# A change to a kernel

A Trainium2 kernel in raw Bass. Each change is traced through the code before it is run; then its result is given, and at the end why.

## The inputs

From the reference program:

~~~python
D_MODEL = 2048
BATCH = 1
SEQ = 512
DEPTH = 2
N_EVEN = (DEPTH + 1) // 2
N_ODD = DEPTH // 2
RWKV_WIDTH = D_MODEL // 2
RWKV_HEAD = 64
RWKV_HEADS = RWKV_WIDTH // RWKV_HEAD
RWKV_LORA = 64
S5_WIDTH = D_MODEL // 2
S5_GROUP = 16
S5_GROUPS = S5_WIDTH // S5_GROUP
S5_STATE = 64
A_IN = 4 * RWKV_WIDTH + 2 * RWKV_LORA
B_IN = 2 * S5_WIDTH
EVEN_IN = A_IN + B_IN
EVEN_MIX = RWKV_WIDTH + S5_WIDTH
MLA_HEADS = 16
QK_NOPE = 128
QK_ROPE = 64
V_HEAD = 128
Q_LORA = 512
KV_LORA = 512
MLA_WIDTH = MLA_HEADS * V_HEAD
ODD_IN = Q_LORA + KV_LORA + QK_ROPE + MLA_WIDTH
ROPE_BASE = 10000.0
Q_BLOCK = 128
NORM_EPS = 1e-6
LNX_EPS = 64e-5
kernel_name = 'hybrid_rwkv7_s5_mla_trunk'
~~~

The reference program's inputs, by name, type and shape:

~~~text
x: float32 [1, 512, 2048]
c: float32 [1, 2048]
positions: int32 [1, 512]
ev_ada_w: float32 [1, 2048, 6144]
ev_ada_b: float32 [1, 6144]
ev_norm_pre: float32 [1, 2048]
ev_norm_post: float32 [1, 2048]
ev_w_in: float32 [1, 2048, 6272]
ev_mu: float32 [1, 4224]
ev_w0: float32 [1, 1024]
ev_w2: float32 [1, 64, 1024]
ev_a0: float32 [1, 1024]
ev_a2: float32 [1, 64, 1024]
ev_k_k: float32 [1, 1024]
ev_k_a: float32 [1, 1024]
ev_r_k: float32 [1, 1024]
ev_lnx_g: float32 [1, 1024]
ev_lnx_b: float32 [1, 1024]
ev_lam_re: float32 [1, 64, 64]
ev_lam_im: float32 [1, 64, 64]
ev_log_dt: float32 [1, 64]
ev_b_re: float32 [1, 64, 64, 16]
ev_b_im: float32 [1, 64, 64, 16]
ev_c_re: float32 [1, 64, 16, 64]
ev_c_im: float32 [1, 64, 16, 64]
ev_d: float32 [1, 1024]
ev_glu_w: float32 [1, 1024, 1024]
ev_glu_b: float32 [1, 1024]
ev_w_out: float32 [1, 2048, 2048]
od_ada_w: float32 [1, 2048, 6144]
od_ada_b: float32 [1, 6144]
od_norm_pre: float32 [1, 2048]
od_norm_post: float32 [1, 2048]
od_w_in: float32 [1, 2048, 3136]
od_q_norm: float32 [1, 512]
od_w_q_up: float32 [1, 512, 3072]
od_kv_norm: float32 [1, 512]
od_w_kv_up: float32 [1, 512, 4096]
od_w_out: float32 [1, 2048, 2048]
~~~

## The kernel

This version passes the check below. Parts that the changes do not touch are left out, as marked.

~~~python
import concourse.bass as bass
from concourse import mybir
from contextlib import ExitStack
import numpy as np
F32 = mybir.dt.float32
F32R = mybir.dt.float32r
ALU = mybir.AluOpType
ACT = mybir.ActivationFunctionType
AX = mybir.AxisListType
P = 128
D = 2048
L = 512
# ... lines 13 to 16 left out
HN = 64
CH = 64
NC = L // CH
LEVELS = 6
DECAY = float(np.exp(-0.5))
# ... lines 22 to 44 left out
VECTORS = (("c", 16), ("mu", 33), ("pre0", 16), ("ab0", 32), ("w0", 8), ("a0", 8),
           ("kk", 8), ("ka", 8), ("rk", 8), ("lnxg", 8), ("lnxb", 8), ("glub", 8),
# ... lines 47 to 51 left out
class Chain:
    def __init__(self, eng, sem):
        self.eng, self.sem, self.base, self.n = eng, sem, 0, 0
# ... lines 55 to 61 left out
    def enter(self, i, per, first=0):
        self.saved, self.per = self.base + self.n, per
        self.base, self.n = i * per + (self.saved - first * per), 0
# ... lines 65 to 86 left out
def rwkv_jobs():
# ... lines 88 to 93 left out
    for u in range(2):
        jobs.add(("bonus", u), "dve")
        for x in "bk":
            for c in range(0, NC, 2):
                jobs.add(("pairs", x, u, c), "dve")
        for x in "bkv":
            for c in range(0, NC, 4):
                jobs.add(("turn", x, u, c), "act")
    for n in range(LEVELS):
        for u in range(2):
            for c in range(0, NC, 4):
                jobs.add(("at", n, u, c), "dve")
        for u in range(2 if n else 0):
            for c in range(0, NC, 4):
# ... lines 108 to 110 left out
    for c in range(NC):
# ... lines 112 to 122 left out
def s5_count(turn, key, among=tuple(S5_JOBS)):
# ... lines 124 to 156 left out
def trunk(nc, A, out):
    ctx = ExitStack()
    with ctx:
# ... lines 160 to 163 left out
        def sb(name, shape, dt=F32):
            size = 4
            for n in shape[1:]:
                size *= n
            here = top[0]
            top[0] += (size + 31) // 32 * 32
            assert top[0] <= start + slab_bytes, (name, top[0] - start - slab_bytes)
            return nc.alloc_sbuf_tensor_at(name, shape, dt, offset=here)
        def sem(name):
            return ctx.enter_context(nc.semaphore(name))
# ... lines 174 to 199 left out
        res = [sb(f"res{s}", [P, 2, L]) for s in range(2)]
        ures = [sb(f"ures{s}", [P, TT, 256]) for s in range(2)]
        assert top[0] <= top1
        keep2 = keep + (D + L) * 4
        top[0] = top1
        post_b = sb("post_b", [P, D])
        acc = sb("acc", [P, 3, D])
        here = top[0]
        ztmp = sb("ztmp", [P, 2, L])
        top[0] = here
        diag1 = acc[:, 2, 0:TT * P].rearrange("p (t q) -> p t q", t=TT)
        ada2 = [sb(f"ada2_{s}", [P, D]) for s in range(2)]
        here = top[0]
        ada1 = [sb(f"ada1_{s}", [P, D]) for s in range(A_SLOTS)]
        top[0] = here
        zh = sb("zh", [P, KT, L], F32R)
        zl = sb("zl", [P, KT, L], F32R)
        top[0] = keep2
        blk1 = sb("blk1", [P, P])
        starts = sb("starts", [P, L])
        tri = sb("tri", [P, 3 * CH])
        corner = sb("corner", [P, LEVELS + 1, P])
        two = lambda name, shape: [sb(f"{name}{u}", shape) for u in range(2)]
        rkv = two("rkv", [P, 3, L])
        lora = two("lora", [P, 2, P])
        rwkv_gate = top[0]
        sg = two("sg", [P, L])
        rate = two("rate", [P, L])
        cum = two("cum", [P, L])
        grow = two("grow", [P, NC, CH + 1])
        bonus = two("bonus", [P, L])
        ra = two("ra", [P, NC, 3 * CH])
        wu = two("wu", [P, 2, P])
# ... lines 233 to 243 stand in the diff
        y_t = [k_t[u][:, 0:4, :].rearrange("p c s -> p (c s)") for u in range(2)]
        top[0] = keep2
        top[0] = keep2 + P * 4
        swap = sb("swap", [P, P])
        sign = sb("sign", [P, 2])
        expo = sb("expo", [P, NP])
        count = sb("count", [P, C8])
        lam = sb("lam", [P, 3, G])
        assert top[0] <= keep2 + (P + L) * 4
        top[0] = keep2 + (P + L) * 4
        bc = sb("bc", [P, 4, G, GP])
        top[0] += rwkv_gate - top[0] - 2 * P * 2 * 4
        d_row = sb("d_row", [GP, G, GP])
        zst = sb("zst", [P, GB, C8])
        assert top[0] == rwkv_gate + 2 * L * 4
        e1 = [sb(f"e1_{n}", [P, G]) for n in range(12)]
        pw_re, pw_im, pt1, pt2 = (sb(n, [P, NP, G]) for n in ("pw_re", "pw_im", "pt1", "pt2"))
        turn8, mag8 = sb("turn8", [P, G]), sb("mag8", [P, G])
        bb = [sb(f"bb{n}", [P, GB, GP]) for n in range(2)]
        t5f = sb("t5f", [P, GB, GP])
        turn5 = sb("turn5", [P, GB, C8])
        turn5_tmp = sb("turn5_tmp", [P, GB, C8])
        wvt = sb("wvt", [P, GB, T8, GP])
        wvt2 = sb("wvt2", [P, GB, T8 + 1, GP])
        ucm = sb("ucm", [C8, T8, P])
        ugm = sb("ugm", [C8, GB, P])
        cosc, sinc, decay8, uc = (two(n, [P, GB, C8]) for n in ("cosc", "sinc", "decay8", "uc"))
        wc = two("wc", [P, GB, (T8 + 1) * GP])
        wv, w3 = two("wv", [P, GB, P]), two("w3", [P, GB, P])
        kpad = [sb(f"kpad{n}", [GP, GB, 2 * P]) for n in range(2)]
        t5a, t5b = sb("t5a", [P, GB, C8]), sb("t5b", [P, GB, C8])
        vin, xst = sb("vin", [P, GB, C8]), sb("xst", [P, GB, C8])
        ycm = sb("ycm", [C8, T8, P])
# ... lines 277 to 302 left out
        qn, qp, key9 = ([sb(f"{n}{a}", [P, L]) for a in range(2)] for n in ("qn", "qp", "key"))
        v9 = sb("v9", [P, TT, 2 * P])
        assert top[0] <= keep + 80 * 1024
        top[0] = keep + 144 * 1024
        pt9 = [sb(f"pt9{n}", [P, L]) for n in range(2)]
        neg_tri = sb("neg_tri", [P, P])
        stat = sum_parts
        aj = attention_jobs()
        mix_tiles = y6[:, :, :].rearrange("p a (b t) -> p (a b) t", t=L)
        ps = [ctx.enter_context(nc.psum_tensor(f"ps{i}", [P, 512], F32)) for i in range(8)]
        def col(name, i, n=1):
            o = COLS[name][0]
            return cols[:, o + i:o + i + n]
        def rcol(name, i, j=0, step=1, rows=slice(0, P)):
            o, n = COLS[name]
            return cols[rows, o:o + n // step * step].rearrange("p (a b) -> p a b", b=step)[:, i, j:j + 1]
        raw_full = [sem(f"raw_full{s}") for s in range(2)]
        hi_ready, lo_ready, piece_used = sem("hi_ready"), sem("lo_ready"), sem("piece_used")
        phase_over = sem("phase_over")
        dve_chain, act_chain = sem("dve_chain"), sem("act_chain")
        cols_in, ident_in, x_in, gb_in, gp1_in = (sem(n) for n in (
            "cols_in", "ident_in", "x_in", "gb_in", "gp1_in"))
        consts_set, csilu_set = sem("consts_set"), sem("csilu_set")
        ada1_full = [sem(f"ada1_full{s}") for s in range(A_SLOTS)]
        ada2_full = [sem(f"ada2_full{s}") for s in range(2)]
        ada1_used, ada2_used = sem("ada1_used"), sem("ada2_used")
        acc_ready, mod_sums, mod_ready = sem("acc_ready"), sem("mod_sums"), sem("mod_ready")
        x_normed, x_turned, z_scaled = sem("x_normed"), sem("x_turned"), sem("z_scaled")
        z_ready, root_done = sem("z_ready"), sem("root_done")
        proj_out = sem("proj_out")
        mixed = sem("mixed")
        res_stored = [sem(f"res_stored{s}") for s in range(2)]
        u_stored = [sem(f"u_stored{s}") for s in range(2)]
# ... lines 336 to 342 stand in the diff
            "norm_root", "bonus_ready", "bonus_in", "operands", "v_blocks", "state_zero"))
        y_out, y_centred, y_squared = sem("y_out"), sem("y_centred"), sem("y_squared")
        y_ready, y_copied, y_normed, y_summed = (sem(n) for n in (
            "y_ready", "y_copied", "y_normed", "y_summed"))
        mix_stored = sem("mix_stored")
        s5_in, d_in, ucm_in, kpad_ready, u_grouped, zeros_set = (sem(n) for n in (
            "s5_in", "d_in", "ucm_in", "kpad_ready", "u_grouped", "zeros_set"))
        s_job, s_act = sem("s_job"), sem("s_act")
        s5_angle, s5_sine, s5_mag = sem("s5_angle"), sem("s5_sine"), sem("s5_mag")
        w_ready, x_ready, w3_in = sem("w_ready"), sem("x_ready"), [sem(f"w3_in{n}") for n in range(2)]
        gy_stored = sem("gy_stored")
        gy_in, sgt_in = ([sem(f"{n}{s}") for s in range(2)] for n in ("gy_in", "sgt_in"))
        gy_split, glu_out, glu_mixed = sem("gy_split"), sem("glu_out"), sem("glu_mixed")
        mix_in, mix_split, out_read, h_in, out_scaled, squares_summed = (sem(n) for n in (
            "mix_in", "mix_split", "out_read", "h_in", "out_scaled", "squares_summed"))
        h_ready, h_stored = sem("h_ready"), sem("h_stored")
        rope_in, angle, rope_sine = sem("rope_in"), sem("angle"), sem("rope_sine")
        in1_read, key_rotated, key_folded = (sem(n) for n in (
            "in1_read", "key_rotated", "key_folded"))
        c_squared, c_summed, c_root, c_hi, c_split = (sem(n) for n in (
            "c_squared", "c_summed", "c_root", "c_hi", "c_split"))
        a_job, a_act, a_dve = sem("a_job"), sem("a_act"), sem("a_dve")
        max_ready, probs_ready, o_ready, o_read = (sem(n) for n in (
            "max_ready", "probs_ready", "o_ready", "o_read"))
        block = ctx.enter_context(nc.Block())
        def load_piece(sp, k, n):
            s = n % 2
            if isinstance(k, int) and k == 0 and n < 2:
                pass
            else:
                sp.wait_ge(hi_ready, k * 2 + (n - 1))
                sp.wait_ge(lo_ready, k * 2 + (n - 1))
            sp.dma_start(raw[s][:, :], A["ws"][k + n // 2, s]).then_inc(raw_full[s], 16)
# ... lines 376 to 401 left out
        def _(sp):
# ... lines 403 to 415 left out
            sp.dma_start(gp[0][:, :], A["rows"][0].partition_broadcast(P)).then_inc(gb_in, 16)
            sp.dma_start(post_b[:, :], A["rows"][1].partition_broadcast(P)).then_inc(gb_in, 16)
            load_piece(sp, 0, 2)
            sp.wait_ge(phase_over, 3)
            sp.dma_start(gp[1][:, :], A["rows"][2].partition_broadcast(P)).then_inc(gp1_in, 16)
# ... lines 421 to 435 left out
            sp.dma_start(post_b[:, :], A["rows"][3].partition_broadcast(P)).then_inc(gb_in, 16)
# ... lines 437 to 443 left out
            def load_pair(k, u):
                sp.dma_start(rkv[u][:, :, :], of_pair[k, u, :, 0:3]).then_inc(pair_in[u], 16)
# ... lines 446 to 499 left out
            for h in range(2):
                half = slice(h * FT // 2, (h + 1) * FT // 2)
# ... lines 502 to 524 left out
                load_piece(sp, k, P_OUT0 + 3)
            store_h(h1_d, 0)
            sp.wait_ge(phase_over, 3 * 5)
            sp.dma_start(pos[:, :], A["pos"].partition_broadcast(P)).then_inc(rope_in, 16)
            sp.dma_start(rope_c[:, :], A["rope_c"]).then_inc(rope_in, 16)
            sp.dma_start(fold[:, :], A["fold"]).then_inc(rope_in, 16)
            sp.dma_start(neg_tri[:, :], A["neg_tri"]).then_inc(rope_in, 16)
            load_piece(sp, 0, P_IN1 + 2)
            with sp.Fori(0, 12) as k:
                load_piece(sp, k, P_IN1 + 3)
                load_piece(sp, k, P_IN1 + 4)
            with sp.Fori(0, 8) as k:
                load_piece(sp, k, P_UP + 2)
                load_piece(sp, k, P_UP + 3)
            for first, end in ((0, 2), (2, 7)):
                with sp.Fori(first, end) as k:
                    load_piece(sp, k, P_OUT1 + 2)
                    load_piece(sp, k, P_OUT1 + 3)
                if first == 0:
                    sp.wait_ge(mix_split, 2 * KT)
                    sp.dma_start(x6[:, :, :], h1_d.rearrange("(a p) d -> p a d", p=P)).then_inc(h_in, 16)
            store_h(out[0], 1)
            sp.wait_ge(h_stored, 32 * TT)
        @block.gpsimd
        def _(pool):
            pool.memset(ones[:, :], 1.0).then_inc(consts_set, 1)
            with pool.Fori(0, P_GLU // 2) as k:
                split_lo(pool, k, 0)
                split_lo(pool, k, 1)
            split_lo(pool, P_GLU // 2, 0)
            pool.wait_ge(phase_over, 6)
            for b in (v_d, b_d, k_d):
                for u in range(2):
                    pool.memset(b[u][:, :, :], 0.0).then_inc(blocks_zero, 1)
# ... lines 559 to 564 stand in the diff
                    pool.wait_ge(y_summed, k * 2 + (u + 1))
                    pool.wait_ge(sg_in[u], k * 16 + 16)
                    pool.tensor_tensor(sg[u][:, :], y_t[u], sg[u][:, :], ALU.mult).then_inc(y_ready, 1)
            pool.wait_ge(phase_over, 3 * 3)
            for zeros in (kpad[0][:, :, :], kpad[1][:, :, :], xst[:, :, 0:1]):
                pool.memset(zeros, 0.0).then_inc(zeros_set, 1)
            split_lo(pool, P_GLU // 2, 1)
            with pool.Fori(P_GLU // 2 + 1, N_PIECES // 2) as k:
                split_lo(pool, k, 0)
                split_lo(pool, k, 1)
        @block.scalar
        def _(act):
            ch = Chain(act, act_chain)
            act.wait_ge(cols_in, 16)
            act.activation(csilu[:, :], col("c", 0, 16), ACT.Silu).then_inc(csilu_set, 1)
            def norm_stage(layer, xt, ztmp, squares):
                if layer == 0:
                    act.wait_ge(x_in, 16)
                for t in range(TT):
                    if layer == 1:
                        act.wait_ge(h_ready, t + 1)
                    ch(act.activation(squares[t], xt[:, t, :], ACT.Square, accum_out=small[:, t:t + 1]))
                ch.wait()
                act.activation(small[:, 4:8], small[:, 0:4], ACT.Sqrt, bias=EPS,
                               scale=1.0 / D).then_inc(root_done, 1)
                if layer == 0:
                    split_hi(act, 0, 0)
                act.wait_ge(mod_ready, 3 * layer + 1)
                for k in range(KT):
                    act.wait_ge(x_turned, KT * layer + k + 1)
                    if k >= 2:
                        act.wait_ge(z_ready, KT * layer + k - 1)
                    act.activation(ztmp[:, k % 2, :], ps[2 + k % 2][:, :], ACT.Identity,
                                   bias=modc[layer][:, k:k + 1],
                                   scale=modc[layer][:, 16 + k:17 + k]).then_inc(z_scaled, 1)
# ... lines 600 to 622 left out
            with act.Fori(0, 6) as k:
                ch.enter(k, 2)
# ... lines 625 to 628 left out
            with act.Fori(6, 8) as k:
                ch.enter(k, 4, 6)
# ... lines 631 to 649 left out
            for k in range(8, 10):
                for u in range(2):
                    u_group(k, u, k == 8)
            for k in range(10, 12):
                for u in range(2):
                    if k * 4 + 2 * u + 4 < P_GLU:
                        split_hi(act, k * 2, 2 * u + 3)
                        split_hi(act, k * 2, 2 * u + 4)
                    act.wait_ge(piece_used, k * 4 + (2 * u + 3))
                    act.wait_ge(res_stored[u], 16 * (k - 2))
                    ch(act.activation(res[u][:, 0, :], ps[2 * u][:, :], ACT.Silu))
                    act.activation(res[u][:, 1, :], ps[2 * u + 1][:, :], ACT.Silu).then_inc(proj_out, 1)
                    ch.wait()
                    act.wait_ge(proj_out, k * 2 + (u + 3))
                    act.dma_start(sgate_d[(k - 10) * 2 + u].rearrange("j p t -> p j t"),
                                  res[u][:, :, :]).then_inc(res_stored[u], 16)
            over(act, 2)
            act.wait_ge(blocks_zero, 6)
            act.sem_inc(r_act, 1)
            with act.Fori(0, FT // 2) as k:
                ch.enter(k, 2)
                def job(key):
                    act.wait_ge(r_job, k * len(rj.jobs) + rj.number(key))
                    return ps[rj.bank(key)]
                for u in range(2):
                    act.wait_ge(pair_in[u], k * 32 + 32)
                    act.activation(sq[u][:, :], rkv[u][:, 1, :], ACT.Square,
                                   scale=rcol("kk", k, u, 2)).then_inc(key_squared, 1)
                for u in range(2):
                    b = job(("decay", u))
                    act.activation(cum[u][:, :], b[:, :], ACT.Sigmoid,
                                   bias=rcol("w0", k, u, 2)).then_inc(r_act, 1)
                    b = job(("rate", u))
# ... lines 683 to 702 stand in the diff
                        for c in range(0, NC, 4):
                            b = job(("turn", x, u, c))
                            act.activation(to[u][:, c:c + 4, :].rearrange("p c s -> p (c s)"),
                                           b[:, :], ACT.Copy).then_inc(r_act, 1)
                for u in range(2):
                    act.wait_ge(r_dve, k * rj.total("dve") + (1 + rj.copies(("bonus", u))))
                    act.activation(bonus[u][:, :], bonus[u][:, :], ACT.Identity,
                                   bias=rcol("lnxb", k, u, 2)).then_inc(bonus_ready, 1)
                for c in range(NC):
                    for n, x in enumerate("wu"):
                        for u in range(2):
                            b = job((x, c, u))
                            act.activation(wu[u][:, n, :], b[:, 0:P], ACT.Copy).then_inc(r_act, 1)
                for u in range(2):
                    act.wait_ge(y_centred, k * 2 + (u + 1))
                    act.activation(sq[u][:, :], y_t[u], ACT.Square).then_inc(y_squared, 1)
                for u in range(2):
                    b = job(("var", u))
                    act.activation(root[u][:, :], b[:, :], ACT.Sqrt, bias=LNX_EPS,
                                   scale=1.0 / HN).then_inc(r_act, 1)
                ch.leave(FT // 2)
            over(act, 3)
            act.wait_ge(y_ready, FT + 2)
            act.wait_ge(s5_in, 16 * 6)
            act.activation(e1[0][:, :], lam[:, 2, :], ACT.Exp).then_inc(s5_mag, 1)
            act.wait_ge(s5_angle, 1)
            act.activation(e1[3][:, :], e1[1][:, :], ACT.Exp).then_inc(s5_mag, 1)
            act.activation(pt1[:, :, :], pw_re[:, :, :], ACT.Exp).then_inc(s5_mag, 1)
            act.activation(mag8[:, :], mag8[:, :], ACT.Exp).then_inc(s5_mag, 1)
            act.activation(e1[4][:, :], e1[2][:, :], ACT.Sin, scale=SAFE_TURN).then_inc(s5_sine, 1)
            act.activation(e1[5][:, :], e1[2][:, :], ACT.Sin, scale=SAFE_TURN / 2).then_inc(s5_sine, 1)
            act.activation(pt2[:, :, :], pw_im[:, :, :], ACT.Sin, scale=SAFE_TURN / 2).then_inc(s5_sine, 1)
            act.wait_ge(s5_sine, 3)
            act.activation(pw_im[:, :, :], pw_im[:, :, :], ACT.Sin, scale=SAFE_TURN).then_inc(s5_sine, 1)
# ... lines 737 to 744 left out
            def sines(k, n):
                act.wait_ge(s5_angle, k * 2 + (n + 2))
                ch(act.activation(cosc[n][:, :, :], turn5[:, :, :], ACT.Sin, scale=SAFE_TURN / 2))
                act.activation(sinc[n][:, :, :], turn5[:, :, :], ACT.Sin, scale=SAFE_TURN)\
# ... lines 749 to 785 left out
            def act_turn(turn, b, f, g):
                if not isinstance(turn, int) and turn[1] == 0:
                    ch.enter(turn[0], 2, 1)
# ... lines 789 to 817 left out
            def out_stage(layer):
# ... lines 819 to 823 left out
                with act.Fori(0, turns) as k:
                    ch.enter(k, 6)
# ... lines 826 to 832 left out
                act.activation(small[:, 4:8], small[:, 0:4], ACT.Sqrt, bias=EPS,
                               scale=1.0 / D).then_inc(root_done, 1)
# ... lines 835 to 841 left out
            act.activation(r2[:, :], r1[:, :], ACT.Sin, scale=SAFE_TURN / 2).then_inc(rope_sine, 1)
            act.wait_ge(rope_sine, 1)
            act.activation(r1[:, :], r1[:, :], ACT.Sin, scale=SAFE_TURN).then_inc(rope_sine, 1)
# ... lines 845 to 850 left out
            with act.Fori(0, 2) as k:
                ch.enter(k, 2)
# ... lines 853 to 856 left out
            for first, end in ((0, 2), (2, 4)):
                with act.Fori(first, end) as k:
                    ch.enter(k, 2, first)
# ... lines 860 to 863 left out
                if first == 0:
                    act.wait_ge(c_summed, 1)
                    for n, to in enumerate((ktmp, rms_kv)):
                        act.activation(to[:, :], ps[4 + n][:, :], ACT.Sqrt, bias=EPS,
                                       scale=1.0 / 512).then_inc(c_root, 1)
# ... lines 869 to 873 left out
            with act.Fori(0, H // 2) as k:
# ... lines 875 to 881 left out
                for a in range(2):
                    for b in range(TT):
# ... lines 884 to 886 left out
                        act.activation(probs[a][:, b, 0:w], p[:, 0:w], ACT.Exp, scale=SCALE,
# ... lines 888 to 899 left out
        def _(pe):
# ... lines 901 to 987 left out
                if k == 10:
                    pe.wait_ge(mod_ready, 3)
                    column_sums(ps[4]).then_inc(mod_sums, 1)
            pe.wait_ge(proj_out, 2 + 24)
            over(pe, 2)
            with pe.Fori(0, FT // 2) as k:
                def has_read(*keys):
                    for who, count in (("dve", r_dve), ("act", r_act)):
                        counts = [1 + rj.copies(x) for x in keys if rj.engine(x) == who]
                        if counts:
                            pe.wait_ge(count, k * rj.total(who) + max(counts))
                def bank(key, *needs):
                    old = rj.before(key)
                    has_read(*needs, *([] if old is None else [old]))
                    return ps[rj.bank(key)]
                def mm(out_ap, a, b, start, stop):
                    return pe.matmul(out_ap, a, b, start=start, stop=stop)
                pe.wait_ge(r_act, k * rj.total("act") + 1)
                pe.wait_ge(r_dve, k * rj.total("dve") + 1)
                for u in range(2):
                    pe.wait_ge(pair_in[u], k * 32 + 32)
                    for n, x in enumerate(("decay", "rate")):
                        b = bank((x, u))
                        mm(b[:, :], lora[u][:, n, :], lo_in[:, :], True, True).then_inc(r_job, 1)
                for u in range(2):
                    b = bank(("norm", u))
                    pe.wait_ge(mask_in, 64)
                    pe.wait_ge(key_squared, k * 2 + (u + 1))
                    mm(b[:, :], blk1[:, :], sq[u][:, :], True, True).then_inc(r_job, 1)
                for u in range(2):
                    b = bank(("bonus", u))
                    pe.wait_ge(bonus_in, k * 2 + (u + 1))
                    mm(b[:, :], blk1[:, :], bonus[u][:, :], True, True).then_inc(r_job, 1)
# ... lines 1021 to 1027 stand in the diff
                            last.then_inc(r_job, 1)
                    for x, src in (("b", b_d), ("k", k_d), ("v", v_d)):
                        for c in range(0, NC, 4):
                            b = bank(("turn", x, u, c))
                            if x == "v":
                                pe.wait_ge(v_blocks, k * 4 + (2 * u + 2))
                            for i in range(4):
                                last = pe.transpose(b[:, i * P:(i + 1) * P],
                                                    src[u][:, c + i, :], ident[:, :])
                            last.then_inc(r_job, 1)
                for n in range(LEVELS):
                    for u in range(2):
                        for c in range(0, NC, 4):
                            b = bank(("at", n, u, c), ("pairs", "b", u, c + 2) if n == 0 else
                                     ("at", 0, u, c) if n == 1 else ("inv", n - 1, u, c))
                            for i in range(4):
                                if n == 0:
                                    last = pe.transpose(b[:, i * P:(i + 1) * P],
                                                        rb[u][:, c + i, CH:], ident[:, :])
                                else:
                                    last = mm(b[:, i * P:(i + 1) * P], rb[u][:, c + i, CH:],
                                              inv[u][:, c + i, :], True, True)
                            last.then_inc(r_job, 1)
                    for u in range(2 if n else 0):
                        for c in range(0, NC, 4):
                            for x in ("inv", "invT") if n < LEVELS - 1 else ("invT",):
                                b = bank((x, n, u, c), ("at", n, u, c),
                                         *([("invT", n - 1, u, c)] if n > 1 else []))
                                for i in range(4):
                                    t = inv_t[u][:, c + i, :]
                                    y = at_inv[u][:, c + i, :]
                                    last = mm(b[:, i * P:(i + 1) * P], *((t, y) if x == "inv" else (y, t)),
                                              True, True)
                                last.then_inc(r_job, 1)
                for c in range(NC):
                    old, new = c % 2, (c + 1) % 2
                    for u in range(2):
                        b = bank(("w", c, u), *([] if c else [("turn", "v", u, 4),
                                                              ("pairs", "k", u, 6)]))
                        mm(b[:, 0:P], rk[u][:, c, CH:], v_t[u][:, c, :], True, False)
# ... lines 1068 to 1071 left out
                        mm(b[:, 0:P], ra[u][:, c, CH:], state[u][:, old, :], False, True)\
# ... lines 1073 to 1084 left out
                    for u in range(2):
                        y = ps[6 + u][:, c * CH:(c + 1) * CH]
                        mm(y, state[u][:, old, :], ra[u][:, c, 0:CH], True, False)
                        mm(y, wu[u][:, 1, :], rb[u][:, c, 0:CH], False, False)
                        last = mm(y, v_t[u][:, c, :], rk[u][:, c, 0:CH], False, True)
                        if c == NC - 1:
# ... lines 1091 to 1095 left out
                for u in range(2):
                    b = bank(("var", u))
                    pe.wait_ge(y_squared, k * 2 + (u + 1))
                    mm(b[:, :], blk1[:, :], sq[u][:, :], True, True).then_inc(r_job, 1)
# ... lines 1100 to 1217 left out
            with pe.Fori(0, H // 2) as k:
                def read9(*keys):
                    for who, count in (("dve", a_dve), ("act", a_act)):
                        turn = aj.total(who)
                        counts = [turn + aj.copies(x) for x in keys if aj.engine(x) == who]
# ... lines 1223 to 1257 left out
                for a in range(2):
                    for b in range(TT):
                        w, q = (b + 1) * P, slice(b * P, (b + 1) * P)
# ... lines 1261 to 1309 left out
        def _(dve):
# ... lines 1311 to 1413 left out
            with dve.Fori(2, 8) as k:
                ch.enter(k, 6, 2)
# ... lines 1416 to 1419 left out
            with dve.Fori(8, 10) as k:
                for u in range(2):
                    add_ada2(k, u, 3)
            dve.wait_ge(ada2_used, 4 * KT)
            dve.sem_inc(acc_ready, 1)
            dve.wait_ge(mod_sums, 3)
            finish_gate(1)
            dve.sem_inc(mod_ready, 1)
            dve.wait_ge(mod_sums, 4)
            finish_columns(1, ps[4])
            dve.sem_inc(mod_ready, 1)
            over(dve, 2)
            for u in range(2):
                ch(dve.memset(ra[u][:, :, :], 0.0))
                ch(dve.memset(grow[u][:, :, 0:1], 1.0))
            ch.wait()
            dve.wait_ge(blocks_zero, 6)
            dve.wait_ge(mask_in, 64)
            def rwkv_turn(k):
                def read(key):
                    dve.wait_ge(r_job, k * len(rj.jobs) + rj.number(key))
                    return ps[rj.bank(key)]
                chunks = lambda ap: ap.rearrange("p (c t) -> p c t", c=NC)
                for u in range(2):
                    dve.memset(state[u][:, 0, :], 0.0).then_inc(state_zero, 1)
                dve.wait_ge(y_normed, k * 2 + 2)
                for u in range(2):
                    b = read(("norm", u))
                    ch(dve.tensor_scalar(root[u][:, :], b[:, :], 1e-24, None, ALU.max))
                    ch.wait()
                    dve.sem_inc(norm_max, 1)
                    dve.sem_inc(r_dve, 1)
                for u in range(2):
# ... lines 1453 to 1460 stand in the diff
                    ch(dve.reciprocal(root[u][:, :], root[u][:, :]))
                    ch(dve.tensor_scalar(bv[u][:, :], rate[u][:, :], -1.0, rcol("ka", k, u, 2),
                                         ALU.add, ALU.mult))
                    ch.wait()
                    ch(dve.scalar_tensor_tensor(kn[u][:, :], key, rcol("kk", k, u, 2),
                                                root[u][:, :], ALU.mult, ALU.mult))
                    ch(dve.scalar_tensor_tensor(kp[u][:, :], bv[u][:, :], 1.0, key,
                                                ALU.add, ALU.mult))
                    ch.wait()
                    ch(dve.scalar_tensor_tensor(bonus[u][:, :], r, rcol("rk", k, u, 2),
                                                kp[u][:, :], ALU.mult, ALU.mult))
# ... lines 1472 to 1477 stand in the diff
                    for h in range(2):
                        rows, blk = slice(64 * h, 64 * h + 64), slice(64 * h, 64 * h + 64)
                        ch(dve.scalar_tensor_tensor(
                            ra[u][rows, :, CH + 64 * h:CH + 64 * h + 64], chunks(kn[u][rows, :]),
# ... lines 1482 to 1492 stand in the diff
                    for x, to in (("b", rb), ("k", rk)):
                        for c in range(0, NC, 2):
                            b = read(("pairs", x, u, c))
                            dve.tensor_tensor(
# ... lines 1497 to 1502 stand in the diff
                    for c in range(0, NC, 4):
                        b = read(("at", 0, u, c))
                        over_4 = lambda m: m.unsqueeze(1).broadcast_to((P, 4, P))
                        t, t_t = inv[u][:, c:c + 4, :], inv_t[u][:, c:c + 4, :]
                        ch(dve.tensor_tensor(t, quad(b), over_4(corner[:, 0, :]), ALU.mult))
                        ch(dve.tensor_tensor(t_t, rb[u][:, c:c + 4, CH:], over_4(corner[:, LEVELS, :]),
                                             ALU.mult))
                        ch.wait()
                        ch(dve.tensor_tensor(t, t, eye, ALU.add))
                        ch(dve.tensor_tensor(t_t, t_t, eye, ALU.add))
                        ch.wait()
                        dve.sem_inc(r_dve, 1)
                for n in range(1, LEVELS):
                    for u in range(2):
                        for c in range(0, NC, 4):
                            b = read(("at", n, u, c))
                            dve.tensor_tensor(
                                at_inv[u][:, c:c + 4, :], quad(b),
                                corner[:, n, :].unsqueeze(1).broadcast_to((P, 4, P)), ALU.mult)\
                               .then_inc(r_dve, 1)
                    for u in range(2):
                        for c in range(0, NC, 4):
                            for x, to in (("inv", inv), ("invT", inv_t)) if n < LEVELS - 1 else \
                                    (("invT", inv_t),):
                                b = read((x, n, u, c))
                                t = to[u][:, c:c + 4, :]
                                dve.tensor_tensor(t, quad(b), t, ALU.add).then_inc(r_dve, 1)
                for c in range(NC):
                    for u in range(2):
                        b = read(("s", c, u))
                        dve.tensor_scalar(state[u][:, (c + 1) % 2, :], b[:, 0:P],
                                          grow[u][:, c, CH:], None, ALU.mult).then_inc(r_dve, 1)
                for u in range(2):
                    dve.wait_ge(y_out, k * 2 + (u + 1))
                    dve.tensor_copy(y_t[u], ps[6 + u][:, :]).then_inc(y_copied, 1)
                for u in range(2):
                    b = read(("mean", u))
                    ch(dve.scalar_tensor_tensor(y_t[u], b[:, :], -1.0 / HN, y_t[u],
                                                ALU.mult, ALU.add))
                    ch.wait()
                    dve.sem_inc(r_dve, 1)
                    dve.sem_inc(y_centred, 1)
                for u in range(2):
                    y = y_t[u]
                    dve.wait_ge(r_act, k * rj.total("act") + 1 + rj.copies(("var", u)))
                    ch(dve.reciprocal(root[u][:, :], root[u][:, :]))
                    ch.wait()
                    dve.scalar_tensor_tensor(y, y, rcol("lnxg", k, u, 2), root[u][:, :],
                                             ALU.mult, ALU.mult).then_inc(y_normed, 1)
# ... lines 1552 to 1558 stand in the diff
            def do(ins):
                ch(ins)
                ch.wait()
            def tt(o, a, b, op):
                do(dve.tensor_tensor(o, a, b, op))
            def ts(o, a, s1, op0, s2=None, op1=ALU.bypass):
                do(dve.tensor_scalar(o, a, s1, s2, op0, op1))
            def fraction(x, tmp):
                ts(tmp, x, MAGIC, ALU.add)
                ts(tmp, tmp, -MAGIC, ALU.add)
                tt(x, x, tmp, ALU.subtract)
            def to_turns(x, tmp):
                ts(tmp, x, 1.0 / TURN, ALU.mult, MAGIC, ALU.add)
                ts(tmp, tmp, -MAGIC, ALU.add)
                do(dve.scalar_tensor_tensor(x, tmp, -TURN_A, x, ALU.mult, ALU.add))
                do(dve.scalar_tensor_tensor(x, tmp, -TURN_B, x, ALU.mult, ALU.add))
                ts(x, x, 1.0 / TURN, ALU.mult, 0.5, ALU.min)
                ts(x, x, -0.5, ALU.max)
            e = [x[:, :] for x in e1]
            lam_re, lam_im = lam[:, 0, :], lam[:, 1, :]
            over_g = lambda ap: ap.unsqueeze(1).broadcast_to((P, NP, G))
            powers = expo[:, :].unsqueeze(2).broadcast_to((P, NP, G))
            dve.wait_ge(y_ready, FT + 2)
            dve.wait_ge(s5_in, 16 * 6)
            dve.wait_ge(s5_mag, 1)
            tt(e[1], lam_re, e[0], ALU.mult)
            tt(e[2], lam_im, e[0], ALU.mult)
            to_turns(e[2], e[6])
            tt(pw_re[:, :, :], over_g(e[1]), powers, ALU.mult)
            tt(pw_im[:, :, :], over_g(e[2]), powers, ALU.mult)
            fraction(pw_im[:, :, :], pt2[:, :, :])
            ts(mag8[:, :], e[1], float(T8), ALU.mult)
            ts(turn8[:, :], e[2], float(T8), ALU.mult)
            fraction(turn8[:, :], e[6])
# ... lines 1593 to 1627 left out
            def tables(turn, k, n):
# ... lines 1629 to 1639 left out
                def outer(o, first, powers_n, one, two):
# ... lines 1641 to 1645 left out
                    one, two = (ap.unsqueeze(2).broadcast_to(shape) for ap in (one, two))
                    ch(dve.tensor_tensor(o, pr, one, ALU.mult))
                    ch(dve.tensor_tensor(wvt2[:, :, 0:m, :], pi, two, ALU.mult))
# ... lines 1649 to 1693 left out
            def dve_turn(turn, b, f, g):
                if not isinstance(turn, int) and turn[1] == 0:
                    ch.enter(turn[0], 2 * 30, 1)
# ... lines 1697 to 1740 left out
            def finish_layer(layer):
                dve.wait_ge(mix_split, KT * (layer + 1))
                with dve.Fori(0, 4) as k:
                    ch.enter(k, 8)
# ... lines 1745 to 1839 left out
            with dve.Fori(0, FT // 2) as k:
                ch.enter(k, 26)
                attention_turn(k, True)
                ch.leave(FT // 2)
            with dve.Fori(FT // 2, H // 2) as k:
                ch.enter(k, 24, FT // 2)
# ... lines 1846 to 1852 left out
def arrange(i):
    f = lambda n: np.ascontiguousarray(i[n])
    def groups(w, rows, width):
        n = w.shape[1] // width
        w = w.reshape(rows // P, P, n, width).transpose(2, 1, 0, 3)
        return w.reshape(-1, P, rows // P * width)
# ... lines 1859 to 1884 left out
    vec = {"c": f("c")[0], "mu": f("ev_mu")[0], "pre0": f("ev_norm_pre")[0],
           "ab0": f("ev_ada_b")[0, :2 * D], "w0": f("ev_w0")[0], "a0": f("ev_a0")[0],
           "kk": f("ev_k_k")[0], "ka": f("ev_k_a")[0], "rk": f("ev_r_k")[0],
# ... lines 1888 to 1891 left out
    return {
# ... lines 1893 to 1895 left out
        "rows": np.stack([f("ev_ada_b")[0, 2 * D:], f("ev_norm_post")[0],
# ... lines 1897 to 1906 left out
def lora_and_masks(f):
# ... lines 1908 to 1911 left out
    head, t = i // CH, i % CH
    tri = np.concatenate([t[:, None] <= np.arange(CH)[None],
# ... lines 1914 to 1917 left out
    return {"lora": lora, "tri": tri.astype(np.float32), "corner": corner.astype(np.float32),
            "blk1": (head[:, None] == head[None]).astype(np.float32),
            "starts": np.tile((np.arange(L) % CH != 0).astype(np.float32), (P, 1))}
# ... lines 1921 to 1947 left out
~~~

## The check

Each version is built for the chip and then run in the instruction-level simulator with its race detector on. The run must end, and the outputs must be finite and agree with the reference within bounds. A version can fail by a data race, a semaphore race, a deadlock, NaN or inf, wrong values, a read of memory that it has not written, or a refusal by the build. The simulator fills memory that was never written with NaN and refuses most reads of bytes that still belong to an earlier tile.

## Change 1, to the kernel above

~~~diff
--- before.py
+++ after.py
@@ -233,11 +233,10 @@
         state = two("state", [P, 2, P])
         b_t, k_t, v_t = two("b_t", [P, NC, P]), two("k_t", [P, NC, P]), two("v_t", [P, NC, P])
         here = top[0]
-        shrink = two("shrink", [P, L])
-        kn, sq, root = two("kn", [P, L]), two("sq", [P, L]), two("root", [P, L])
-        kp, bv = two("kp", [P, L]), two("bv", [P, L])
+        shrink, kn, sq, root, kp, bv = zip(*[[sb(f"{n}{u}", [P, L]) for n in (
+            "shrink", "kn", "sq", "root", "kp", "bv")] for u in range(2)])
         top[0] = here
-        rb, rk = two("rb", [P, NC, 3 * CH]), two("rk_", [P, NC, 3 * CH])
+        rb, rk = zip(*[[sb(f"{n}{u}", [P, NC, 3 * CH]) for n in ("rb", "rk_")] for u in range(2)])
         b_d, k_d, v_d = two("b_d", [P, NC, P]), two("k_d", [P, NC, P]), two("v_d", [P, NC, P])
         inv, at_inv, inv_t = b_d, k_d, v_d
         rj = rwkv_jobs()
@@ -336,7 +335,7 @@
         mask_in = sem("mask_in")
         pair_in, sg_in = ([sem(f"{n}{u}") for u in range(2)] for n in ("pair_in", "sg_in"))
         r_job, r_dve, r_act = sem("r_job"), sem("r_dve"), sem("r_act")
-        blocks_zero = sem("blocks_zero")
+        blocks_zero, keys_decayed = sem("blocks_zero"), sem("keys_decayed")
         key_squared, cum_done, exp_done, norm_max = (sem(n) for n in (
             "key_squared", "cum_done", "exp_done", "norm_max"))
         norm_root, bonus_ready, bonus_in, operands, v_blocks, state_zero = (sem(n) for n in (
@@ -559,6 +558,15 @@
             pool.sem_inc(y_ready, 2)
             with pool.Fori(0, FT // 2) as k:
                 for u in range(2):
+                    pool.wait_ge(exp_done, k * 2 + (u + 1))
+                    pool.wait_ge(bonus_in, k * 2 + (u + 1))
+                    for h in range(2):
+                        rows, blk = slice(64 * h, 64 * h + 64), slice(64 * h, 64 * h + 64)
+                        pool.tensor_tensor(
+                            k_d[u][rows, :, blk], kp[u][rows, :].rearrange("p (c t) -> p c t", c=NC),
+                            shrink[u][rows, :].rearrange("p (c t) -> p c t", c=NC), ALU.mult)\
+                            .then_inc(keys_decayed, 1)
+                for u in range(2):
                     pool.wait_ge(bonus_ready, k * 2 + (u + 1))
                     pool.wait_ge(y_normed, k * 2 + (u + 3))
                     pool.tensor_tensor(y_t[u], y_t[u], bonus[u][:, :], ALU.add).then_inc(y_summed, 1)
@@ -683,20 +691,20 @@
                     act.activation(rate[u][:, :], b[:, :], ACT.Sigmoid,
                                    bias=rcol("a0", k, u, 2)).then_inc(r_act, 1)
                 for u in range(2):
+                    act.wait_ge(norm_max, k * 2 + (u + 1))
+                    act.activation(root[u][:, :], root[u][:, :], ACT.Sqrt).then_inc(norm_root, 1)
+                for u in range(2):
+                    act.wait_ge(cum_done, k * 2 + (u + 1))
+                    ch(act.activation(grow[u][:, :, 1:], cum[u][:, :].rearrange(
+                        "p (c t) -> p c t", c=NC), ACT.Exp, scale=-DECAY))
+                    act.activation(shrink[u][:, :], cum[u][:, :], ACT.Exp, scale=DECAY)\
+                       .then_inc(exp_done, 1)
+                for u in range(2):
                     for h in range(2):
                         act.activation(
                             v_d[u][64 * h:64 * h + 64, :, 64 * h:64 * h + 64],
                             rkv[u][64 * h:64 * h + 64, 2, :].rearrange("p (c t) -> p c t", c=NC),
                             ACT.Copy).then_inc(v_blocks, 1)
-                for u in range(2):
-                    act.wait_ge(norm_max, k * 2 + (u + 1))
-                    act.activation(root[u][:, :], root[u][:, :], ACT.Sqrt).then_inc(norm_root, 1)
-                for u in range(2):
-                    act.wait_ge(cum_done, k * 2 + (u + 1))
-                    ch(act.activation(grow[u][:, :, 1:], cum[u][:, :].rearrange(
-                        "p (c t) -> p c t", c=NC), ACT.Exp, scale=-DECAY))
-                    act.activation(shrink[u][:, :], cum[u][:, :], ACT.Exp, scale=DECAY)\
-                       .then_inc(exp_done, 1)
                 act.wait_ge(y_ready, k * 2 + 2)
                 for u in range(2):
                     for x, to in (("b", b_t), ("k", k_t), ("v", v_t)):
@@ -1021,7 +1029,10 @@
                     for x, src in (("b", b_d), ("k", k_d)):
                         for c in range(0, NC, 2):
                             b = bank(("pairs", x, u, c))
-                            pe.wait_ge(operands, k * 2 + (u + 1))
+                            if x == "b":
+                                pe.wait_ge(operands, k * 2 + (u + 1))
+                            else:
+                                pe.wait_ge(keys_decayed, k * 4 + (2 * u + 2))
                             for i in range(2):
                                 last = mm(b[:, i * 192:i * 192 + 192], src[u][:, c + i, :],
                                           ra[u][:, c + i, :], True, True)
@@ -1453,8 +1464,8 @@
                     dve.wait_ge(r_act, k * rj.total("act") + 1 + rj.copies(("decay", u)))
                     dve.tensor_tensor_scan(cum[u][:, :], starts[:, :], cum[u][:, :], 0.0,
                                            ALU.mult, ALU.add).then_inc(cum_done, 1)
-                for u in range(2):
-                    r, key, v = (rkv[u][:, n, :] for n in range(3))
+                def keys(u):
+                    r, key = (rkv[u][:, n, :] for n in range(2))
                     dve.wait_ge(y_ready, k * 2 + 2)
                     dve.wait_ge(norm_root, k * 2 + (u + 1))
                     dve.wait_ge(r_act, k * rj.total("act") + 1 + rj.copies(("rate", u)))
@@ -1472,6 +1483,7 @@
                     ch(dve.tensor_tensor(bv[u][:, :], kn[u][:, :], rate[u][:, :], ALU.mult))
                     ch.wait()
                     dve.sem_inc(bonus_in, 1)
+                def decayed(u):
                     dve.wait_ge(exp_done, k * 2 + (u + 1))
                     ch(dve.tensor_tensor(ra[u][:, :, 0:CH], chunks(rkv[u][:, 0, :]),
                                          grow[u][:, :, 1:], ALU.mult))
@@ -1482,11 +1494,9 @@
                             -1.0, grow[u][rows, :, 0:CH], ALU.mult, ALU.mult))
                         ch(dve.tensor_tensor(b_d[u][rows, :, blk], chunks(bv[u][rows, :]),
                                              chunks(shrink[u][rows, :]), ALU.mult))
-                        ch(dve.tensor_tensor(k_d[u][rows, :, blk], chunks(kp[u][rows, :]),
-                                             chunks(shrink[u][rows, :]), ALU.mult))
                     ch.wait()
                     dve.sem_inc(operands, 1)
-                for u in range(2):
+                def take_pairs(u):
                     b = read(("bonus", u))
                     dve.tensor_tensor(bonus[u][:, :], b[:, :], rkv[u][:, 2, :], ALU.mult)\
                        .then_inc(r_dve, 1)
@@ -1497,6 +1507,14 @@
                                 to[u][:, c:c + 2, :], b[:, 0:384].rearrange("p (c s) -> p c s", c=2),
                                 tri[:, :].unsqueeze(1).broadcast_to((P, 2, 3 * CH)), ALU.mult)\
                                .then_inc(r_dve, 1)
+                keys(0)
+                decayed(0)
+                keys(1)
+                dve.wait_ge(keys_decayed, k * 4 + 2)
+                take_pairs(0)
+                decayed(1)
+                dve.wait_ge(keys_decayed, k * 4 + 4)
+                take_pairs(1)
                 quad = lambda b: b[:, :].rearrange("p (c s) -> p c s", c=4)
                 eye = ident[:, :].unsqueeze(1).broadcast_to((P, 4, P))
                 for u in range(2):
@@ -1552,7 +1570,7 @@
             dve.sem_inc(r_dve, 1)
             dve.sem_inc(y_normed, 2)
             with dve.Fori(0, FT // 2) as k:
-                ch.enter(k, 48)
+                ch.enter(k, 44)
                 rwkv_turn(k)
                 ch.leave(FT // 2)
             over(dve, 3)
~~~

### Trace

1. Hunks in order.
- SBUF layout: `shrink, kn, sq, root, kp, bv` (2048 B per partition each) and `rb, rk` (8*192*4 = 6144 B each) become grouped by `u` instead of by name.
- A new semaphore `keys_decayed`.
- Pool gains four `tensor_tensor` writes of `k_d` blocks per turn.
- ACT: the `v_d` copies move from before the `root` Sqrt to after the `shrink` Exp.
- PE: the wait for `("pairs", "k")` becomes `keys_decayed`, `k*4 + (2*u+2)`.
- DVE: the operand loop is split into `keys` and `decayed`, and the loop after it becomes `take_pairs`. The `k_d` products leave, and the order becomes keys 0, decayed 0, keys 1, pairs 0, decayed 1, pairs 1.
- Chain constant: 48 to 44.

2. Layout, from `here`. New u=0: shrink0 at 0, kn0 2048, sq0 4096, root0 6144, kp0 8192, bv0 10240; u=1 repeats from 12288. After `top[0] = here`: rb0 0-6144, rk_0 6144-12288, rb1 12288-18432, rk_1 18432-24576. Both totals are 24576 as before, so nothing after them moves. Thus rb0 and rk0 cover only u=0's temporaries. `zip(*...)` yields pairs indexed by `u`, in the order of the names; tile names stay unique. In the old layout rb0 held shrink1 and rk0 held root1, so this regrouping is what the interleaved order needs.

3. Does `take_pairs(0)` overwrite something still read? It writes rb0 (shrink0, kn0, sq0) and rk0 (root0, kp0, bv0).
- sq0 is read by PE's norm matmul; DVE has passed `read(("norm", u))` for both u.
- root0 is touched by ACT's Sqrt; `norm_root` was awaited in `keys(0)`.
- shrink0 is written by ACT; `exp_done` was awaited. DVE's own reads end at the `ch.wait()` of `decayed(0)`.
- shrink0 and kp0 are also read by Pool; `dve.wait_ge(keys_decayed, k * 4 + 2)` stands just before `take_pairs(0)`.

For u=1 the wait is 4k+4 before `take_pairs(1)`. Between them `decayed(1)` reads kn1, bv1, shrink1, all from 12288 upward. Closed.

4. Pool operands. `k_d[u][rows, :, blk]` is [64, 8, 64]; both rearranged inputs are [64, 8, 64], float32, all in SBUF, starting at partition 0 or 64. Pool touches no PSUM. The Trainium skill's GPSIMD page warns that consecutive Pool instructions do not order different cores. Each product stays on its own partitions, and kp and shrink come from DVE and ACT, so no value crosses Pool cores. The earlier Pool memset of `k_d` is ordered by a semaphore round trip: DVE waits `blocks_zero` 6 before its first turn, and Pool waits `bonus_in`, incremented by DVE in that turn.

5. Are kp and shrink complete when Pool starts? kp is followed by `ch.wait()` before `bonus` is formed, and `dve.sem_inc(bonus_in, 1)` comes after another. shrink carries `.then_inc(exp_done, 1)` itself. Pool's targets are 2k+1 and 2k+2: in turn 0, 1 and 2; in turn 2, 5 and 6; in turn 3 (the last, since FT = 8 by the eight columns of "w0" per layer), 7 and 8. One engine increments each semaphore in order.

6. `k_d` doubles as `at_inv`. May Pool overwrite it in turn k+1 while PE still reads the old? `bonus_in` of turn k+1 follows DVE's completed previous turn. That turn waited for the `invT` jobs of level 5, the last readers. In the same turn DVE writes `at_inv` only after `read(("at", 1, u, c))`, and PE does those jobs after `pairs k` and `turn k`. Both are behind the PE wait on `keys_decayed`. Pool writes diagonal blocks only, as the removed DVE lines did, so the zeros elsewhere are the same as before.

7. PE counts. Pool increments `keys_decayed` in the order u0h0, u0h1, u1h0, u1h1. PE needs 4k+2 for u=0 and 4k+4 for u=1; turn 0: 2, 4; turn 3: 14, 16. `pairs b` keeps `operands`, which covers ra and b_d. `pairs k` also reads ra; the PE already passed `operands` for that u in the preceding `b` jobs. `turn k` has no wait of its own but follows. Closed.

8. Deadlock? PE's pairs loop lies inside the bonus loop's `for u`, so jobs run bonus 0, pairs 0, turns 0, bonus 1, pairs 1, turns 1, matching `rwkv_jobs`.
- DVE reaches `take_pairs(0)` after needing norm, decay, norm_root, rate, exp, `y_ready` 2k+2 and Pool u=0.
- Pool u=0 needs `bonus_in` 2k+1 and `exp_done` 2k+1, both earlier.
- PE's pairs 0 may wait for banks freed by `take_pairs(0)` itself, which copies in job order.
- `decayed(1)` then posts `operands` 2k+2, on which PE waits only after turns 0. Bonus 1 has its input from `keys(1)`, issued earlier.
- Pool u=1 needs `bonus_in` 2k+2, from `keys(1)`, before DVE waits on 4k+4.
- DVE's `y_ready` 2k+2 in `keys` is the initial 2 plus Pool's previous turns, so the new Pool head does not close a cycle.

The r_dve sequence remains norm, norm, bonus 0, pairs 0, bonus 1, pairs 1; `decayed` adds none.

9. The ACT move. `norm_max` and `cum_done` come from DVE without any need of `v_blocks`, so ACT does not block. `v_d` is `inv_t` of the last turn, whose readers precede the r_job count ACT already awaited at `decay`. PE's `turn v` still waits `v_blocks`, and DVE rewrites `inv_t` only after those turns. Does ACT's read of `rkv[u][.., 2, :]` now lose protection against the next `load_pair`? Formerly `exp_done` implied the copies; now it does not. The waits of the SP reload are in left-out lines, so this cannot be settled directly. A wait on `y_ready`, `bonus_ready` or anything after the turns would still cover it, because those follow `v_blocks`. The residue is a risk, not a finding.

10. Reuse in the y part. sq0 now lies in rb0, formerly in rb1. ACT squares after `y_centred`; DVE posts that after waiting on both `y_out` values and the `mean` job, so PE has finished with both rb tiles. root0 is written after the `var` job. In turn k+1 ACT writes sq after having itself waited for the `var` jobs that read sq.

11. Chain count per turn: norm 2; keys 6*2 = 12; decayed 1 + 2*2 = 5, times 2 = 10; level 0 4*4 = 16; mean 2; reciprocal 2. Total 44, equal to `ch.enter(k, 44)`. With the removed four it was 48. The dropped `v` has no remaining use: `take_pairs` names `rkv[u][:, 2, :]`. ACT's chain still has two entries per turn.

12. Weighing. Ordering, counts, layout and operands all agree. The riskiest new access is DVE's overwrite of shrink0 and kp0 through rb0 and rk0 while Pool reads them, closed by `dve.wait_ge(keys_decayed, k * 4 + 2)`. A data race on the rkv reload through unseen SP waits is the one possibility remaining. The forecast is a pass.

Verdict before the run: it passes the check (chance of passing: 84 in 100).

### Result

The version passed the check.

## Why change 1 passed

A near version failed with a data race:

~~~text
RaceCondition: Single-core race (core 0)
WRITE(rb0_129) without proper synchronization with prior op READ(shrink0_117) which is Pool instruction #85, but this WRITE is only synchronized with Pool instructions through #84.
Prior Instruction I-922 :  PL TensorTensor wait:S[bonus_in]>=R[Pool_tmp_918] out=[dt.float32@k_d0_135_set:[[1024, 64], [128, 8], [1, 64]]] in=[dt.float32@kp0_125_set:[[512, 64], [1, 512]], dt.float32@shrink0_117_set:[[512, 64], [1, 512]]] op=AluOpType.mult  update:S[keys_decayed]++1
[cut]
~~~

From that version to this one:

~~~diff
--- before.py
+++ after.py
@@ -234,9 +234,8 @@
         b_t, k_t, v_t = two("b_t", [P, NC, P]), two("k_t", [P, NC, P]), two("v_t", [P, NC, P])
         here = top[0]
-        shrink = two("shrink", [P, L])
-        kn, sq, root = two("kn", [P, L]), two("sq", [P, L]), two("root", [P, L])
-        kp, bv = two("kp", [P, L]), two("bv", [P, L])
+        shrink, kn, sq, root, kp, bv = zip(*[[sb(f"{n}{u}", [P, L]) for n in (
+            "shrink", "kn", "sq", "root", "kp", "bv")] for u in range(2)])
         top[0] = here
-        rb, rk = two("rb", [P, NC, 3 * CH]), two("rk_", [P, NC, 3 * CH])
+        rb, rk = zip(*[[sb(f"{n}{u}", [P, NC, 3 * CH]) for n in ("rb", "rk_")] for u in range(2)])
         b_d, k_d, v_d = two("b_d", [P, NC, P]), two("k_d", [P, NC, P]), two("v_d", [P, NC, P])
         inv, at_inv, inv_t = b_d, k_d, v_d
@@ -1512,6 +1511,8 @@
                 decayed(0)
                 keys(1)
+                dve.wait_ge(keys_decayed, k * 4 + 2)
+                take_pairs(0)
                 decayed(1)
-                take_pairs(0)
+                dve.wait_ge(keys_decayed, k * 4 + 4)
                 take_pairs(1)
                 quad = lambda b: b[:, :].rearrange("p (c s) -> p c s", c=4)
~~~

The place most easily broken is the reuse of SBUF bytes. `rb0` and `shrink0` both start at the address saved in `here`, and `shrink0` is now read by another engine, Pool, in the new `k_d` product. The rule, from the code and the message: DVE may write `rb0` only once it is synchronized with the Pool read, here by a wait on `keys_decayed`, which that read increments. DVE's own `ch.wait()` does not cover that read, and the PE jobs for `("pairs", "b", ...)` wait on `operands` and on their banks, never on `keys_decayed`.

`dve.wait_ge(keys_decayed, k * 4 + 2)` before `take_pairs(0)` covers both u=0 products, and `k * 4 + 4` covers those of u=1. The near version had neither wait on DVE. Its message names exactly this pair: WRITE(rb0_129) against READ(shrink0_117) by I-922, the Pool multiply into `k_d0` that updates `keys_decayed`. Before the change DVE made this product itself and its `ch.wait()` closed it.

The regrouped layout is the other half. In the old one `rb0` covered `shrink0`, `shrink1` and `kn0`, so `take_pairs(0)` ahead of `decayed(1)` would have destroyed `shrink1` (not run). Now `rb0` and `rk_0` cover bytes 0 to 12288 from `here`, u=0's six temporaries alone.

On a chip. No chip run of this version is shown, and a pass in the simulator leaves that open.

The trace in hindsight. The forecast was right. Step 3 decided it, with the layout sum of step 2: it named Pool's reads of shrink0 and kp0 and the wait that closes them; the shrink0 read under the write of rb0 is the pair in the near version's message. The recounts hold: 24576 bytes in both layouts, `keys_decayed` targets 2, 4 and 14, 16, and 2+12+10+16+2+2 = 44 chain entries. Step 9 rested on left-out SP waits for the `rkv` reload, and step 10 on the left-out `y_out` increment; the pass settles both for the simulator. Step 5 inferred FT = 8 from a column count, and its definition is not printed.

To carry over. When one product moves to another engine and its inputs share bytes with a later tile, check that the writer of that tile is ordered after the moved reader's completion, as here by a wait on its semaphore, and recompute which temporaries each overlay covers if the order of the halves changes.
